# A change to a kernel

A Trainium2 kernel in raw Bass. Each change is traced through the code before it is run; then its result is given, and at the end why.

## The inputs

From the reference program:

~~~python
D_MODEL = 1024
BATCH = 1
SEQ = 512
DEPTH = 2
N_MIXERS = 2
N_HEADS = 16
HEAD_DIM = D_MODEL // N_HEADS
ATTN_WIDTH = N_HEADS * HEAD_DIM
Q_BLOCK = 128
CONV_WIDTH = D_MODEL
CONV_TAPS = 3
PLE_DIM = 256
N_ATTN_LAYERS = (DEPTH + 1) // 2
N_CONV_LAYERS = DEPTH // 2
ATTN_IN_COLS = 4 * ATTN_WIDTH + N_HEADS
CONV_IN_COLS = 4 * CONV_WIDTH
RMS_EPS = 1e-6
kernel_name = "fox_shortconv_interleaved_hybrid"
_drawn_inputs = setup_inputs
def setup_inputs(seed: int = 0) -> dict:
    key = jax.random.key(seed)
    ks = jax.random.split(key, 16)
    f32 = jnp.float32
    d = D_MODEL
    x = jax.random.normal(ks[0], (BATCH, SEQ, d), f32)
    p = jax.random.normal(ks[1], (DEPTH, BATCH, SEQ, PLE_DIM), f32)
    attn_w_in = jax.random.normal(ks[2], (N_ATTN_LAYERS, d, ATTN_IN_COLS), f32) * d ** -0.5
    attn_b_f = jax.random.uniform(ks[3], (N_ATTN_LAYERS, N_HEADS), f32, 1.0, 4.0)
    attn_w_out = jax.random.normal(ks[4], (N_ATTN_LAYERS, ATTN_WIDTH, d), f32) * ATTN_WIDTH ** -0.5
    conv_w_in = jax.random.normal(ks[5], (N_CONV_LAYERS, d, CONV_IN_COLS), f32) * d ** -0.5
    conv_kernel = jax.random.normal(ks[6], (N_CONV_LAYERS, CONV_TAPS, CONV_WIDTH), f32) * CONV_TAPS ** -0.5
    conv_w_out = jax.random.normal(ks[7], (N_CONV_LAYERS, CONV_WIDTH, d), f32) * CONV_WIDTH ** -0.5
    norm_pre = 1.0 + 0.05 * jax.random.normal(ks[8], (DEPTH, d), f32)
    norm_post = 1.0 + 0.05 * jax.random.normal(ks[9], (DEPTH, d), f32)
    pe_norm = 1.0 + 0.05 * jax.random.normal(ks[10], (DEPTH, d), f32)
    pe_w_gate = jax.random.normal(ks[11], (DEPTH, d, d), f32) * d ** -0.5
    pe_w_proj = jax.random.normal(ks[12], (DEPTH, PLE_DIM, d), f32) * PLE_DIM ** -0.5
    return {"x": x, "p": p,
            "attn_w_in": attn_w_in, "attn_b_f": attn_b_f, "attn_w_out": attn_w_out,
            "conv_w_in": conv_w_in, "conv_kernel": conv_kernel, "conv_w_out": conv_w_out,
            "norm_pre": norm_pre, "norm_post": norm_post,
            "pe_norm": pe_norm, "pe_w_gate": pe_w_gate, "pe_w_proj": pe_w_proj}
def setup_inputs(seed=0):
    import zlib
    import numpy as np
    out = dict(_drawn_inputs(seed))
    spreads = {}
    factors = {'pe_norm': 5.23}
    for name, (base, spread) in spreads.items():
        noise = np.random.default_rng([zlib.crc32(name.encode()), seed]).standard_normal(out[name].shape)
        drawn = base * np.exp(spread * noise) if base else spread * noise
        out[name] = __import__('jax').numpy.asarray(drawn.astype(out[name].dtype))
    for name, factor in factors.items():
        out[name] = (out[name] * factor).astype(out[name].dtype)
    return out
~~~

## The kernel

This version passes the check below. Parts that the changes do not touch are left out, as marked.

~~~python
from contextlib import ExitStack
import numpy as np
import concourse.bass as bass
from concourse import mybir
F32 = mybir.dt.float32
F32R = mybir.dt.float32r
ALU = mybir.AluOpType
ACT = mybir.ActivationFunctionType
P = 128
SEQ = 512
D = 1024
KT = D // P
TT = SEQ // P
HEADS = 16
DH = D // HEADS
PAIRS = HEADS // 2
PLE = 256
PLE_KT = PLE // P
TAPS = 3
EPS = 1e-6
MASKED = -1e30
RING = 4
RAW = 2
LOGIT_BUFS = 4
PT_STEP = (TT - 1) * P
PLE_STEPS = KT // 2
WIDE = 2
STEP_QKVZ = 0
TAIL_STEPS = 2 * (KT - 1) + PLE_STEPS
STEP_OUT = [STEP_QKVZ + 4 * PAIRS, STEP_QKVZ + 4 * PAIRS + TAIL_STEPS + 4 * KT]
STEP_PLE = [s + KT - 1 for s in STEP_OUT]
STEP_GATE = [s + PLE_STEPS for s in STEP_PLE]
STEP_CONV = STEP_OUT[0] + TAIL_STEPS
SLOT_QKVZ = 0
SLOT_OUT = [SLOT_QKVZ + 4 * PAIRS, SLOT_QKVZ + 4 * PAIRS + 6 * KT]
SLOT_GATE = [s + KT for s in SLOT_OUT]
SLOT_CONV = SLOT_GATE[0] + KT
SLOTS = SLOT_GATE[1] + KT
PLE_AFTER = 5
F_PART = 32
TR_BANKS = 3
POOL_TILES = [1, 4]
USE_V = 0
USE_T = -8
ACT_H = [0, 3 * KT]
ACT_U = [KT, 4 * KT]
ACT_G = [2 * KT, 5 * KT]
SCORE_AT = {0: 0, 1: 1, 2: 2, 3: 3, 6: 4, 7: 5, 8: 6, 9: 7}
TRANSPOSE_AT = {3: 0, 4: 1, 5: 2, 6: 3, 9: 4, 10: 5, 11: 6, 12: 7}
PV_AT = {8: 0, 13: 1}
SUM_AT = {9: 0, 14: 1}
WEIGHTS_AT = 2
V_AT = 14
GROUPS = 16
BEHIND = 3
def wait(eng, sem, count):
    if not isinstance(count, int) or count > 0:
        eng.wait_ge(sem, count)
def stream(slot):
    return slot + PLE_KT * sum(slot > s + PLE_AFTER for s in SLOT_OUT)
def tile_step(first, m):
    return first + m - (m > WIDE)
def trunk(nc, xT_in, pT_in, weights, f_in, b_f_in, pre_in, post_in, pe_in, taps_in, outT):
    negc_dram = nc.dram_tensor("negc_scratch", [HEADS, SEQ], F32).ap()
    ctx = ExitStack()
    with ctx:
        def sb(name, shape, dt=F32, at=ctx):
            return at.enter_context(nc.sbuf_tensor(name, shape, dt))
        def sem(name):
            return ctx.enter_context(nc.semaphore(name))
        xT = sb("xT", [P, KT, SEQ])
        act_hi = [sb(f"act{i}_hi", [P, KT, SEQ], F32R) for i in range(2)]
        act_lo = [sb(f"act{i}_lo", [P, KT, SEQ], F32R) for i in range(2)]
        w_raw = [sb(f"w_raw{i}", [P, KT, P]) for i in range(RAW)]
# ... lines 75 to 84 left out
        rs = sb("rs", [P, SEQ])
# ... lines 86 to 91 left out
        sq = [sb(f"sq{i}", [P, SEQ], at=norms) for i in range(2)]
        acc = sb("acc", [P, SEQ], at=norms)
# ... lines 94 to 118 left out
        w_ple_hi = sb("w_ple_hi", [P, PLE_KT, D], F32R, late)
        w_ple_lo = sb("w_ple_lo", [P, PLE_KT, D], F32R, late)
# ... lines 121 to 136 left out
        scaled = [sb(f"scaled{i}", [P, SEQ], at=attn) for i in range(2)]
        z_tanh = sb("z_tanh", [P, SEQ], at=attn)
        z_silu = sb("z_silu", [P, SEQ], at=attn)
        q_hi = [[sb(f"q_hi{b}{h}", [P, SEQ], F32R, attn) for h in range(2)] for b in range(2)]
        q_lo = [[sb(f"q_lo{b}{h}", [P, SEQ], F32R, attn) for h in range(2)] for b in range(2)]
# ... lines 142 to 144 left out
        ps_pj = [ctx.enter_context(nc.psum_tensor(f"ps_pj{i}", [P, SEQ], F32)) for i in range(2)]
        ps_sc = [ctx.enter_context(nc.psum_tensor(f"ps_sc{i}", [P, SEQ], F32)) for i in range(2)]
        ps_tr = [ctx.enter_context(nc.psum_tensor(f"ps_tr{i}", [P, SEQ], F32)) for i in range(TR_BANKS)]
        ps_o = ctx.enter_context(nc.psum_tensor("ps_o", [P, SEQ], F32))
# ... lines 149 to 154 left out
        w_loaded = [sem(f"w_loaded{i}") for i in range(RAW)]
        w_hi_done = sem("w_hi_done")
        w_ready = sem("w_ready")
        pj_done = sem("pj_done")
        pj_free = [sem(f"pj_free{i}") for i in range(2)]
# ... lines 160 to 166 left out
        consts = sem("consts")
        mean_ready = sem("mean_ready")
        x_sq = sem("x_sq")
        x_acc = sem("x_acc")
        act_hi_done = sem("act_hi_done")
        act_ready = sem("act_ready")
        f_chain = sem("f_chain")
        f_act = sem("f_act")
        negc_stored = sem("negc_stored")
        bias_loaded = [sem(f"bias_loaded{h}") for h in range(2)]
        bias_ready = [sem(f"bias_ready{h}") for h in range(2)]
        q_hi_done = sem("q_hi_done")
        k_hi_done = sem("k_hi_done")
        qk_ready = sem("qk_ready")
        v_hi_done = sem("v_hi_done")
        z_tanh_done = sem("z_tanh_done")
        sc_done = sem("sc_done")
        logit_ready = sem("logit_ready")
        exp_done = sem("exp_done")
        rec_done = sem("rec_done")
        prob_ready = sem("prob_ready")
        pt_hi_done = sem("pt_hi_done")
        pv_done = sem("pv_done")
        o_half_done = sem("o_half_done")
        o_free = sem("o_free")
# ... lines 192 to 194 left out
        sq_ready = sem("sq_ready")
        acc_done = sem("acc_done")
        acc_hi_done = sem("acc_hi_done")
        acc_ready = sem("acc_ready")
# ... lines 199 to 215 left out
        block = ctx.enter_context(nc.Block())
        def count(c, per, m0, jj):
            return c + per * m0 + 2 * per * jj
        def halved(c, per, m0, jj):
            return (c + per * m0) // 2 + per * jj
        def tr_uses(c, m0, jj):
            return c // TR_BANKS + 9 // TR_BANKS * (m0 + 2 * jj)
        def last_step(slot):
            for l in range(2):
                for first_slot, first in ((SLOT_OUT[l], STEP_OUT[l]), (SLOT_GATE[l], STEP_GATE[l])):
                    m = slot - first_slot
                    if 0 <= m < KT:
                        return tile_step(first, m + (m == WIDE))
            return slot + (TAIL_STEPS - 2 * KT) * (slot >= SLOT_CONV)
        def causal(pt, i):
            part = pt[:, i * P:i * P + PT_STEP * (i + 1)]
            return part.rearrange("p (k c) -> p k c", c=PT_STEP)[:, :, 0:P]
        @block.sync
        def _(sp):
            def load_slot(slot, place):
                wait(sp, w_ready, slot - RAW + 1)
                src = weights[bass.ds(slot, 1), :, :].rearrange("o p (k c) -> p (o k) c", c=P)
                sp.dma_start(w_raw[place % RAW][:], src).then_inc(w_loaded[place % RAW], 16)
            def load_bias(a, h):
                wait(sp, logit_ready, 8 * a - 8 + 4 * h + 4)
                for i in range(TT):
                    n = (i + 1) * P
                    row = negc_dram[bass.ds(2 * a + h, 1), 0:n]
                    sp.dma_start(bias[h][:, i, 0:n], row.to_broadcast([P, n])).then_inc(bias_loaded[h], 16)
# ... lines 245 to 260 left out
            def turn(m):
                load_bias(m, 0)
                load_slot(7 + 4 * m, 7)
                load_bias(m, 1)
                for j in range(8, 11):
                    load_slot(j + 4 * m, j)
# ... lines 267 to 287 left out
        def _(pool):
            nc.gpsimd.memset(ident[:], 0.0).then_inc(consts, 1)
            pool.wait_ge(consts, 1)
            nc.gpsimd.affine_select(out=ident[:], in_=ident[:], compare_op=ALU.not_equal, fill=1.0, base=0,
                                    pattern=[[-1, P]], channel_multiplier=1).then_inc(consts, 1)
            nc.gpsimd.memset(mean_f[:], 1.0 / D).then_inc(consts, 1)
            nc.gpsimd.memset(future[:], 0.0).then_inc(consts, 1)
            pool.wait_ge(consts, 4)
            nc.gpsimd.affine_select(out=future[:], in_=future[:], compare_op=ALU.is_ge, fill=MASKED, base=0,
                                    pattern=[[-1, P]], channel_multiplier=1).then_inc(consts, 1)
            pool.wait_ge(consts, 5)
            def weight_lo(slot, place):
                pool.wait_ge(w_hi_done, slot + stream(place) - place + 1)
                nc.gpsimd.tensor_tensor(w_lo[place % RING][:], w_raw[stream(place) % RAW][:], w_hi[place % RING][:],
                                        ALU.subtract).then_inc(w_ready, 1)
            def ple_weight_lo(l):
                for k in range(PLE_KT):
                    position = SLOT_OUT[l] + l * PLE_KT + PLE_AFTER + 1 + k
                    pool.wait_ge(w_hi_done, position + 1)
                    nc.gpsimd.tensor_tensor(w_ple_lo[:, k], w_raw[position % RAW][:].rearrange("p k c -> p (k c)"),
                                            w_ple_hi[:, k], ALU.subtract).then_inc(w_ready, 1)
            def mask(a, h):
                pool.wait_ge(bias_loaded[h], 64 * a + 64)
                for i in range(TT):
                    diagonal = bias[h][:, i, i * P:(i + 1) * P]
                    nc.gpsimd.tensor_tensor(diagonal, diagonal, future[:], ALU.add).then_inc(bias_ready[h], 1)
            def turn(m):
                weight_lo(3 + 4 * m, 3)
                weight_lo(4 + 4 * m, 4)
                mask(m, 0)
                weight_lo(5 + 4 * m, 5)
                weight_lo(6 + 4 * m, 6)
                mask(m, 1)
            pool.wait_ge(f_hi_done, 1)
            nc.gpsimd.tensor_tensor(f_w[:, :, F_PART:2 * F_PART], f_raw[:], f_w[:, :, 0:F_PART], ALU.subtract
                                    ).then_inc(f_ready, 1)
            for slot in range(3):
                weight_lo(slot, slot)
            with pool.Fori(0, PAIRS) as m:
                turn(m)
            def add_square(n):
                pool.wait_ge(sq_ready, n + 1)
                if n % KT == 0:
                    pool.wait_ge(acc_ready, n // KT + 1)
                    nc.gpsimd.tensor_copy(acc[:], sq[n % 2][:]).then_inc(acc_done, 1)
                else:
                    pool.wait_ge(acc_done, n)
                    nc.gpsimd.tensor_tensor(acc[:], acc[:], sq[n % 2][:], ALU.add).then_inc(acc_done, 1)
            for l in range(2):
                for m in range(KT):
                    weight_lo(SLOT_OUT[l] + m + 3, SLOT_OUT[l] + m + 3)
                    if m + 3 == PLE_AFTER:
                        ple_weight_lo(l)
                    add_square(3 * KT * l + m)
                pool.wait_ge(rs_ready, 3 * l + 2)
                for m in range(KT):
                    for i, tile in enumerate(POOL_TILES):
                        if m == 2 * i:
                            nc.gpsimd.tensor_tensor(t_b[i][:], yT[:, tile, :], rs[:], ALU.mult).then_inc(y_scaled, 1)
                    add_square(3 * KT * l + KT + m)
                    if m == 4:
                        weight_lo(SLOT_GATE[l] + 3, SLOT_GATE[l] + 3)
                for m in range(KT):
                    for slot in ([4, 5] if m == 0 else [m + 5]):
                        if slot < KT + 3 * (l == 0):
# ... lines 353 to 355 left out
                if l == 0:
                    with pool.Fori(0, KT) as m:
                        for j in range(4):
                            weight_lo(4 * m + SLOT_CONV + 3 + j, SLOT_CONV + 3 + j)
        @block.scalar
        def _(act):
            def weight_hi(slot, place):
                position = stream(place)
                act.wait_ge(w_loaded[position % RAW], 16 * (position // RAW + 1) + (16 // RAW) * (slot - place))
                if place >= RING:
                    act.wait_ge(pj_done, last_step(place - RING) + 1 + (slot - place))
                nc.scalar.copy(w_hi[place % RING][:], w_raw[position % RAW][:]).then_inc(w_hi_done, 1)
            def ple_weight_hi(l):
                for k in range(PLE_KT):
                    position = SLOT_OUT[l] + l * PLE_KT + PLE_AFTER + 1 + k
                    act.wait_ge(w_loaded[position % RAW], 16 * (position // RAW + 1))
                    nc.scalar.copy(w_ple_hi[:, k], w_raw[position % RAW][:].rearrange("p k c -> p (k c)")
                                   ).then_inc(w_hi_done, 1)
            act.wait_ge(f_loaded, 16)
            nc.scalar.copy(f_w[:, :, 0:F_PART], f_raw[:]).then_inc(f_hi_done, 1)
            act.wait_ge(g_loaded[0], 16)
            for k in range(KT):
                act.wait_ge(x_loaded[k], 16)
                nc.scalar.activation(act_hi[0][:, k, :], xT[:, k, :], ACT.Copy, scale=g_pre[:, 0, k:k + 1]
                                     ).then_inc(act_hi_done, 1)
                wait(act, x_acc, k - 1)
                nc.scalar.activation(sq[k % 2][:], xT[:, k, :], ACT.Square).then_inc(x_sq, 1)
                if k % 2 == 1 and k < 4:
                    weight_hi(k // 2, k // 2)
            def norm_sum(n):
                if n == 0:
                    act.wait_ge(x_acc, KT)
                else:
                    act.wait_ge(acc_done, KT * n)
                wait(act, st_done, n)
                nc.scalar.copy(acc_hi[:], acc[:]).then_inc(acc_hi_done, 1)
            def norm_root(n):
                act.wait_ge(st_done, n + 1)
                nc.scalar.activation(root[:], ps_o[:, 0:2 * TT:2], ACT.Sqrt, bias=EPS).then_inc(root_done, 1)
            def norm_spread(n):
                act.wait_ge(spread_done, n + 1)
                nc.scalar.copy(rs[:], ps_o[:]).then_inc(rs_ready, 1)
            act.wait_ge(f_done, 1)
            nc.scalar.copy(f_half[:], ps_sc[0][F_PART:F_PART + HEADS, :]).then_inc(f_half_done, 1)
            norm_sum(0)
            weight_hi(2, 2)
            norm_root(0)
            norm_spread(0)
            def score_exp(u, m0, jj):
                act.wait_ge(logit_ready, count(u + 1 - 8, 8, m0, jj))
                b, n = u % LOGIT_BUFS, (u % TT + 1) * P
                nc.scalar.activation(logit[b][:, 0:n], logit[b][:, 0:n], ACT.Exp, scale=-1.0, bias=nmax[:, b:b + 1],
                                     accum_out=rsum[:, b:b + 1]).then_inc(exp_done, 1)
            def pt_round(u, m0, jj):
                n = USE_T + 9 * m0 + u
                act.wait_ge(tr_done, count(USE_T + u + 1, 9, m0, jj))
                if u % TT == 0:
                    wait(act, pv_done, count(u // TT - 2, 2, m0, jj))
                i = u % TT
                nc.scalar.copy(causal(pt_hi, i), ps_tr[n % TR_BANKS][:, 0:(i + 1) * P].rearrange("p (k c) -> p k c", c=P)
                               ).then_inc(pt_hi_done, 1)
            def head_half(h, m0, jj):
                act.wait_ge(pv_done, count(h - 1, 2, m0, jj))
                wait(act, o_free, count(h + 1 - 4, 2, m0, jj))
                own, other = slice(h * DH, h * DH + DH), slice(DH - h * DH, 2 * DH - h * DH)
                nc.scalar.copy(o_half[own, :], ps_o[other, :]).then_inc(o_half_done, 1)
            def turn(m0, jj, project, attend):
                m = m0 + 2 * jj
                b = m0 % 2
                s = STEP_QKVZ + 4 * m0
                for g in range(GROUPS):
                    if attend and g in TRANSPOSE_AT:
                        pt_round(TRANSPOSE_AT[g], m0, jj)
                    if attend and g in SCORE_AT:
                        score_exp(SCORE_AT[g], m0, jj)
                    if g == 1 and attend:
                        act.wait_ge(pj_free[(s - 1) % 2], halved(STEP_QKVZ - 1, 4, m0, jj) + 1)
                        nc.scalar.activation(z_tanh[:], scaled[1][:], ACT.Tanh, scale=0.5
                                             ).then_inc(z_tanh_done, 1)
                    if g in (4, 5) and project:
                        h = g - 4
                        act.wait_ge(pj_free[s % 2], halved(STEP_QKVZ, 4, m0, jj) + 1)
                        for r in range(2):
                            last = nc.scalar.copy(q_hi[b][h][r * DH:r * DH + DH, :], scaled[0][h * DH:h * DH + DH, :])
                        last.then_inc(q_hi_done, 1)
                    if g == 8 and project:
                        act.wait_ge(pj_free[(s + 1) % 2], halved(STEP_QKVZ + 1, 4, m0, jj) + 1)
                        for h in range(2):
                            own = slice(h * DH, h * DH + DH)
                            last = nc.scalar.copy(k_st[b][h][own, :], scaled[1][own, :])
                        last.then_inc(k_hi_done, 1)
                    if g % 4 == WEIGHTS_AT and project:
                        weight_hi(count(3 + g // 4, 4, m0, jj), 3 + 4 * m0 + g // 4)
                    if not attend and g == 3:
                        act.wait_ge(f_chain, 1)
                        nc.scalar.activation(f_ln[:], f_abs[:], ACT.Exp, scale=-1.0).then_inc(f_act, 1)
                        act.wait_ge(f_act, 1)
                        nc.scalar.activation(f_ln[:], f_ln[:], ACT.Ln, bias=1.0).then_inc(f_act, 1)
                    if attend and g in SUM_AT:
                        head_half(SUM_AT[g], m0, jj)
                    if g == V_AT and project:
                        n = USE_V
                        act.wait_ge(tr_done, count(USE_V + 1, 9, m0, jj))
                        wait(act, pv_done, count(0, 2, m0, jj))
                        dst = v_st[:].rearrange("p t (a b c) -> p t a b c", a=2, c=DH)
                        src = ps_tr[n % TR_BANKS][:].rearrange("p (t h c) -> p t h c", h=2, c=DH)
                        for h in range(2):
                            last = nc.scalar.copy(dst[:, :, h, h, :], src[:, :, h, :])
                        last.then_inc(v_hi_done, 1)
                    if attend and g == GROUPS - 1:
                        act.wait_ge(u_ready, m)
                        nc.scalar.copy(act_hi[1][:, bass.ds(m - 1, 1), :], o_u[:].rearrange("p (o c) -> p o c", o=1)
                                       ).then_inc(act_hi_done, 1)
            turn(0, 0, True, False)
            turn(1, 0, True, True)
            with act.Fori(0, (PAIRS - 2) // 2) as jj:
                turn(2, jj, True, True)
                turn(3, jj, True, True)
            turn(PAIRS, 0, False, True)
            def square(n, src):
                wait(act, acc_done, n - 1)
                nc.scalar.activation(sq[n % 2][:], src, ACT.Square).then_inc(sq_ready, 1)
            for l in range(2):
                a_g, a_h = act_hi[l], act_hi[1 - l]
                for m in range(KT):
                    weight_hi(SLOT_OUT[l] + m + 3, SLOT_OUT[l] + m + 3)
                    s = tile_step(STEP_OUT[l], m)
                    if m == WIDE:
                        act.wait_ge(wide_done, 2 * l + 1)
                        bank = ps_wide
                    else:
                        act.wait_ge(pj_done, s + 1)
                        bank = ps_pj[s % 2]
                    square(3 * KT * l + m, bank[:])
                    if m == 0:
                        act.wait_ge(g_loaded[2], 16)
                    last = nc.scalar.activation(yT[:, m, :], bank[:], ACT.Copy, scale=g_post[:, l, m:m + 1])
                    if m != WIDE:
                        last.then_inc(pj_free[s % 2], 1)
                    if m + 3 == PLE_AFTER:
                        ple_weight_hi(l)
                    if m == 6:
                        act.wait_ge(p_loaded, 16 * l + 16)
                        nc.scalar.copy(p_hi[:], p_in[:]).then_inc(p_hi_done, 1)
                norm_sum(3 * l + 1)
                norm_root(3 * l + 1)
                norm_spread(3 * l + 1)
                act.wait_ge(g_loaded[3], 16)
                def ple_copy(m):
                    s = STEP_PLE[l] + m
                    act.wait_ge(pj_done, s + 1)
                    nc.scalar.copy(pleT[:, m, :], ps_pj[s % 2][:]).then_inc(pj_free[s % 2], 1)
                ple_copy(0)
                ple_copy(1)
# ... lines 510 to 518 left out
                def gate_copy(m):
                    wait(act, g_scaled, KT * l + m - 1)
                    if m == WIDE:
                        act.wait_ge(wide_done, 2 * l + 2)
                        nc.scalar.copy(g_raw[m % 2][:], ps_wide[:]).then_inc(g_copied, 1)
                    else:
                        s = tile_step(STEP_GATE[l], m)
                        act.wait_ge(pj_done, s + 1)
                        nc.scalar.copy(g_raw[m % 2][:], ps_pj[s % 2][:]).then_inc(pj_free[s % 2], 1)
                def gate_weight(m):
                    if m < KT + 3 * (l == 0):
                        weight_hi(SLOT_GATE[l] + m, SLOT_GATE[l] + m)
# ... lines 531 to 536 left out
                def gate_next(m):
                    if l == 0 and m >= 0:
                        act.wait_ge(x_new, KT + m + 1)
                        nc.scalar.activation(a_h[:, m, :], xT[:, m, :], ACT.Copy, scale=g_pre[:, 1, m:m + 1]
                                             ).then_inc(act_hi_done, 1)
                        square(2 * KT + m, xT[:, m, :])
                for m in range(KT):
# ... lines 544 to 547 left out
                    act.wait_ge(g_scaled, KT * l + m + 1)
                    nc.scalar.activation(t_b[m % 2][:], t_a[m % 2][:], ACT.Tanh, scale=0.5).then_inc(g_tanh, 1)
                    gate_next(m - 1)
                gate_next(KT - 1)
# ... lines 552 to 566 left out
        def _(dve):
# ... lines 568 to 580 left out
            for k in range(KT):
# ... lines 582 to 586 left out
                if k == 0:
                    nc.vector.tensor_copy(acc[:], sq[0][:]).then_inc(x_acc, 1)
                else:
                    dve.wait_ge(x_acc, k)
                    nc.vector.tensor_tensor(acc[:], acc[:], sq[k % 2][:], ALU.add).then_inc(x_acc, 1)
            dve.wait_ge(f_half_done, 1)
            nc.vector.tensor_tensor(f_x[0][:], ps_sc[0][0:HEADS, :], f_half[:], ALU.add).then_inc(f_self, 1)
            norm(0)
            def f_logits():
                dve.wait_ge(f_self, 1)
                nc.vector.tensor_tensor(f_x[1][:], f_x[0][:], rs[0:HEADS, :], ALU.mult).then_inc(f_self, 1)
                dve.wait_ge(g_loaded[1], 16)
                dve.wait_ge(f_self, 2)
                nc.vector.tensor_scalar(f_x[0][:], f_x[1][:], b_f[:], None, ALU.add).then_inc(f_self, 1)
                dve.wait_ge(f_self, 3)
                nc.vector.scalar_tensor_tensor(f_abs[:], f_x[0][:], -1.0, f_x[0][:], ALU.mult, ALU.max
                                               ).then_inc(f_chain, 1)
            def f_sums():
                dve.wait_ge(f_act, 2)
                nc.vector.scalar_tensor_tensor(f_x[1][:], f_x[0][:], 0.0, f_ln[:], ALU.min, ALU.subtract
                                               ).then_inc(f_chain, 1)
                dve.wait_ge(mean_ready, 2)
                dve.wait_ge(f_chain, 2)
                nc.vector.tensor_tensor_scan(f_negc[:], ones_f[:], f_x[1][:], 0.0, ALU.mult, ALU.subtract
                                             ).then_inc(f_chain, 1)
            def score_logits(u, m0, jj):
                h, i, b, n = u // TT, u % TT, u % LOGIT_BUFS, (u % TT + 1) * P
                dve.wait_ge(sc_done, count(u + 1 - 8, 8, m0, jj))
                if i == 0:
                    dve.wait_ge(bias_ready[h], count(0, 4, m0, jj))
                if u >= LOGIT_BUFS:
                    dve.wait_ge(tr_done, count(USE_T + u - 4 + 1, 9, m0, jj))
                else:
                    wait(dve, tr_done, count(USE_T - 9 + u + 4 + 1, 9, m0, jj))
                nc.vector.memset(gap[:, b:b + 1], 0.0)
                nc.vector.tensor_tensor_reduce(out=logit[b][:, 0:n], in0=ps_sc[u % 2][:, 0:n], in1=bias[h][:, i, 0:n],
                                               scale=-1.0, scalar=3e38, op0=ALU.add, op1=ALU.min,
                                               accum_out=nmax[:, b:b + 1]).then_inc(logit_ready, 1)
            def normalise(u, m0, jj):
                b, n = u % LOGIT_BUFS, (u % TT + 1) * P
                dve.wait_ge(exp_done, count(u + 1 - 8, 8, m0, jj))
                nc.vector.reciprocal(rrec[:, b:b + 1], rsum[:, b:b + 1]).then_inc(rec_done, 1)
                dve.wait_ge(rec_done, count(u + 1 - 8, 8, m0, jj))
                nc.vector.tensor_scalar(logit[b][:, 0:n], logit[b][:, 0:n], rrec[:, b:b + 1], None, ALU.mult
                                        ).then_inc(prob_ready, 1)
            def pt_rest(u, m0, jj):
                n, i = USE_T + 9 * m0 + u, u % TT
                dve.wait_ge(pt_hi_done, count(u + 1 - 8, 8, m0, jj))
                nc.vector.tensor_tensor(causal(pt_lo, i), ps_tr[n % TR_BANKS][:, 0:(i + 1) * P].rearrange("p (k c) -> p k c", c=P),
                                        causal(pt_hi, i), ALU.subtract).then_inc(tr_free[n % TR_BANKS], 1)
            def head_sum(h, m0, jj):
                dve.wait_ge(o_half_done, count(h - 1, 2, m0, jj))
                own = slice(h * DH, h * DH + DH)
                nc.vector.tensor_tensor(o_u[own, :], ps_o[own, :], o_half[own, :], ALU.add).then_inc(o_free, 1)
            def turn(m0, jj, project, attend):
                m = m0 + 2 * jj
                b = m0 % 2
                s = STEP_QKVZ + 4 * m0
                for g in range(GROUPS):
                    for j, at in enumerate((4, 8, 12, 0)):
                        if g == at and (attend if j == 3 else project):
                            step = (s - 1 if j == 3 else s + j) % 2
                            dve.wait_ge(pj_done, count(STEP_QKVZ + (j + 1) % 4, 4, m0, jj))
                            nc.vector.scalar_tensor_tensor(scaled[j % 2][:], ps_pj[step][:], DH ** -0.5 if j == 0 else 1.0,
                                                           rs[:], ALU.mult, ALU.mult).then_inc(pj_free[step], 1)
                    if g == 4 and not attend:
                        f_logits()
                    if g == 6 and not attend:
                        f_sums()
                    if attend and g - 1 in SCORE_AT:
                        normalise(SCORE_AT[g - 1], m0, jj)
                    if attend and g in SCORE_AT:
                        score_logits(SCORE_AT[g], m0, jj)
                    if attend and g in TRANSPOSE_AT:
                        pt_rest(TRANSPOSE_AT[g], m0, jj)
                    if g == 2 and attend:
                        dve.wait_ge(z_tanh_done, m)
                        nc.vector.scalar_tensor_tensor(z_silu[:], z_tanh[:], 1.0, scaled[1][:], ALU.add, ALU.mult)
                    if g in (5, 6) and project:
                        h = g - 5
                        dve.wait_ge(q_hi_done, count(h + 1, 2, m0, jj))
                        for r in range(2):
                            part = slice(h * DH, h * DH + DH)
                            nc.vector.tensor_tensor(q_lo[b][h][r * DH:r * DH + DH, :], scaled[0][part, :],
                                                    q_hi[b][h][part, :], ALU.subtract)
                    if g == 9 and project:
                        dve.wait_ge(k_hi_done, m + 1)
                        for h in range(2):
                            own, other = slice(h * DH, h * DH + DH), slice(DH - h * DH, 2 * DH - h * DH)
                            last = nc.vector.tensor_tensor(k_st[b][h][other, :], scaled[1][own, :],
                                                           k_st[b][h][own, :], ALU.subtract)
                        last.then_inc(qk_ready, 1)
                    if attend and g in SUM_AT:
                        head_sum(SUM_AT[g], m0, jj)
                    if attend and g == GROUPS - 1:
                        dve.wait_ge(o_free, count(0, 2, m0, jj))
                        nc.vector.scalar_tensor_tensor(o_u[:], o_u[:], 0.5, z_silu[:], ALU.mult, ALU.mult
                                                       ).then_inc(u_ready, 1)
                    if g == GROUPS - 1 and project:
                        n = USE_V
                        dve.wait_ge(v_hi_done, m + 1)
                        dst = v_st[:].rearrange("p t (a b c) -> p t a b c", a=2, c=DH)
                        src = ps_tr[n % TR_BANKS][:].rearrange("p (t h c) -> p t h c", h=2, c=DH)
                        for h in range(2):
                            last = nc.vector.tensor_tensor(dst[:, :, h, 1 - h, :], src[:, :, h, :],
                                                           dst[:, :, h, h, :], ALU.subtract)
                        last.then_inc(tr_free[n % TR_BANKS], 1)
                    if attend and g == GROUPS - 1:
                        dve.wait_ge(act_hi_done, m + KT)
                        tile = bass.ds(m - 1, 1)
                        nc.vector.tensor_tensor(act_lo[1][:, tile, :], o_u[:].rearrange("p (o c) -> p o c", o=1),
                                                act_hi[1][:, tile, :], ALU.subtract).then_inc(act_ready, 1)
            turn(0, 0, True, False)
            turn(1, 0, True, True)
# ... lines 701 to 705 left out
            def chain(ins):
                ins.then_inc(v_self, 1)
                chained[0] += 1
                return chained[0]
            for l in range(2):
                a_g, a_h = (act_hi[l], act_lo[l]), (act_hi[1 - l], act_lo[1 - l])
                dve.wait_ge(p_hi_done, l + 1)
                nc.vector.tensor_tensor(p_lo[:], p_in[:], p_hi[:], ALU.subtract).then_inc(p_ready, 1)
                norm(3 * l + 1)
                links = {}
# ... lines 716 to 734 left out
                def gate_rest(m):
                    if l == 0 and m >= 0:
                        dve.wait_ge(act_hi_done, ACT_H[1] + m + 1)
                        nc.vector.scalar_tensor_tensor(a_h[1][:, m, :], xT[:, m, :], g_pre[:, 1, m:m + 1],
                                                       a_h[0][:, m, :], ALU.mult, ALU.subtract
                                                       ).then_inc(act_ready, 1)
# ... lines 741 to 801 left out
        def _(pe):
# ... lines 803 to 811 left out
            def transposes(n, tiles):
                for t, tile in enumerate(tiles):
                    last = nc.tensor.transpose(ps_tr[n % TR_BANKS][:, t * P:(t + 1) * P], tile, ident[:])
                last.then_inc(tr_done, 1)
# ... lines 816 to 824 left out
            def norm_spread(n):
                pe.wait_ge(r_row_done, n + 1)
                for t in range(TT):
                    last = nc.tensor.transpose(ps_o[:, t * P:(t + 1) * P], r_row[:, t, :], ident[:])
                last.then_inc(spread_done, 1)
# ... lines 830 to 852 left out
            def turn(m0, jj, project, attend):
                b = m0 % 2
                for g in range(GROUPS):
                    j = g // 4
                    s = STEP_QKVZ + 4 * m0 + j
                    if attend and g in TRANSPOSE_AT:
                        u = TRANSPOSE_AT[g]
                        pe.wait_ge(prob_ready, count(u + 1 - 8, 8, m0, jj))
                        wait(pe, tr_free[(USE_T + u) % TR_BANKS], tr_uses(USE_T + u, m0, jj))
                        transposes(USE_T + u, [logit[u % LOGIT_BUFS][:, k * P:(k + 1) * P] for k in range(u % TT + 1)])
                    if g == V_AT and project:
                        sv = STEP_QKVZ + 4 * m0 + 2
                        pe.wait_ge(pj_free[sv % 2], halved(STEP_QKVZ + 2, 4, m0, jj) + 1)
                        wait(pe, tr_free[USE_V % TR_BANKS], tr_uses(USE_V, m0, jj))
                        transposes(USE_V, [scaled[0][:, t * P:(t + 1) * P] for t in range(TT)])
                    if attend and g in SCORE_AT:
                        u = SCORE_AT[g]
                        h, i = u // TT, u % TT
                        if g == 0:
                            pe.wait_ge(qk_ready, count(0, 1, m0, jj))
                        if m0 == 1 and g == 0:
                            pe.wait_ge(f_chain, 1)
                        wait(pe, logit_ready, count(u - 8 - 1, 8, m0, jj))
                        queries, keys = slice(i * P, (i + 1) * P), slice(0, (i + 1) * P)
                        nc.tensor.matmul(ps_sc[u % 2][:, keys], q_hi[1 - b][h][:, queries], k_st[1 - b][h][:, keys],
                                         start=True, stop=False)
                        nc.tensor.matmul(ps_sc[u % 2][:, keys], q_lo[1 - b][h][:, queries], k_st[1 - b][h][:, keys],
                                         start=False, stop=True).then_inc(sc_done, 1)
                    if project and (m0 > 0 or j >= 2):
                        if g % 4 == 0:
                            pe.wait_ge(w_ready, count(SLOT_QKVZ + j + 1, 4, m0, jj))
                            wait(pe, pj_free[s % 2], halved(STEP_QKVZ + j, 4, m0, jj))
                        k = 2 * (g % 4)
                        end = products(ps_pj[s % 2], s, act0, [k, k + 1], 0, KT - 1)
                        if g % 4 == 3:
                            end.then_inc(pj_done, 1)
                    elif not project and g < 2 * (KT - 1):
                        j, k = g // (KT - 1), g % (KT - 1)
                        s = STEP_OUT[0] + j
                        if k == 0:
                            pe.wait_ge(w_ready, SLOT_OUT[0] + j + 1)
                            pe.wait_ge(pj_free[s % 2], s // 2)
                        if j == 0:
                            pe.wait_ge(act_ready, ACT_U[0] + k + 1)
                        products(ps_pj[s % 2], SLOT_OUT[0] + j, act1, [k], 0, KT - 1)
                    if attend and g in PV_AT:
                        h = PV_AT[g]
                        n = USE_T + 4 * h + 3
                        pe.wait_ge(tr_free[n % TR_BANKS], tr_uses(n, m0, jj) + 1)
                        wait(pe, o_free, count(h - 2, 2, m0, jj))
                        for k in range(TT):
                            cols = slice(k * PT_STEP + k * P, k * PT_STEP + SEQ)
                            v = v_st[:, k, h * P:(h + 1) * P]
                            nc.tensor.matmul(ps_o[:, k * P:SEQ], v, pt_hi[:, cols], start=k == 0, stop=False)
                            last = nc.tensor.matmul(ps_o[:, k * P:SEQ], v, pt_lo[:, cols], start=False,
                                                    stop=k == TT - 1)
                        last.then_inc(pv_done, 1)
            turn(0, 0, True, False)
            turn(1, 0, True, True)
# ... lines 912 to 915 left out
            def weights_ready(slot, more=0):
                pe.wait_ge(w_ready, stream(slot) + 1 + more)
            def step(s, slot, a, tiles, from_k=0, between={}):
                weights_ready(slot)
                pe.wait_ge(pj_free[s % 2], s // 2)
                for k in range(from_k, KT):
                    if k in between:
                        between[k]()
                    pe.wait_ge(act_ready, tiles + k + 1)
                    end = products(ps_pj[s % 2], slot, a, [k], 0, KT - 1)
                end.then_inc(pj_done, 1)
            def side_by_side(s, slot, a, tiles, wide=False, between={}, from_k=0):
                for k in range(from_k, KT):
# ... lines 929 to 931 left out
                    for j in range(2):
                        if k == 0:
                            weights_ready(slot + j)
                            pe.wait_ge(pj_free[(s + j) % 2], (s + j) // 2)
                        end = products(ps_pj[(s + j) % 2], slot + j, a, [k], 0, KT - 1)
                        if k == KT - 1:
                            end.then_inc(pj_done, 1)
                    if wide:
                        if k == 0:
                            weights_ready(slot + WIDE)
                        end = products(ps_wide, slot + WIDE, a, [k], 0, KT - 1)
                        if k == KT - 1:
                            end.then_inc(wide_done, 1)
            for l in range(2):
                a_u, a_g = (act1, act0) if l == 0 else (act0, act1)
                if l == 0:
                    weights_ready(SLOT_OUT[l] + WIDE)
                    products(ps_wide, SLOT_OUT[l] + WIDE, a_u, range(KT - 1), 0, KT - 1)
                side_by_side(STEP_OUT[l], SLOT_OUT[l], a_u, ACT_U[l], True, from_k=(KT - 1) * (1 - l))
                for m in range(WIDE + 1, KT):
                    step(tile_step(STEP_OUT[l], m), SLOT_OUT[l] + m, a_u, ACT_U[l])
                pe.wait_ge(p_ready, l + 1)
                def ple_tile(bank, m):
                    w = [(w_ple_hi[:, k, m * P:(m + 1) * P], w_ple_lo[:, k, m * P:(m + 1) * P])
                         for k in range(PLE_KT)]
                    return products(bank, 0, (p_hi, p_lo), range(PLE_KT), 0, PLE_KT - 1, w)
                for m in range(PLE_STEPS, KT):
                    ple_tile(ps_ple[m - PLE_STEPS], m)
                    if m == KT - 2:
                        norm_sum(3 * l + 1)
                norm_spread(3 * l + 1)
                for m in range(PLE_STEPS):
                    s = STEP_PLE[l] + m
                    pe.wait_ge(pj_free[s % 2], s // 2)
                    ple_tile(ps_pj[s % 2], m).then_inc(pj_done, 1)
                side_by_side(STEP_GATE[l], SLOT_GATE[l], a_g, ACT_G[l], True,
                             {KT - 1: lambda: norm_sum(3 * l + 2)})
# ... lines 969 to 971 left out
                if l == 0:
                    side_by_side(STEP_CONV, SLOT_CONV, act1, ACT_H[1],
                                 between={KT - 2: lambda: norm_sum(3), KT - 1: lambda: norm_spread(3)})
                    def conv_steps(m, js):
                        for j in js:
                            s, slot = STEP_CONV + j, SLOT_CONV + j
                            weights_ready(slot, 4 * m)
                            pe.wait_ge(pj_free[s % 2], 2 * m + s // 2)
                            end = products(ps_pj[s % 2], slot, act1, range(KT), 0, KT - 1)
                            end.then_inc(pj_done, 1)
                    conv_steps(0, [2, 3])
                    with pe.Fori(1, KT) as m:
                        conv_steps(m, range(4))
def slots(w):
    n = w.shape[1] // P
    return w.reshape(KT, P, n, P).transpose(2, 1, 0, 3).reshape(n, P, D)
def weight_stream(attn_w_in, attn_w_out, conv_w_in, conv_w_out, pe_w_gate, pe_w_proj):
    qkvz = slots(attn_w_in[0][:, :4 * D]).reshape(4, PAIRS, P, D).transpose(1, 0, 2, 3).reshape(4 * PAIRS, P, D)
    bchz = slots(conv_w_in[0]).reshape(4, KT, P, D)
    chbz = bchz[[1, 2, 0, 3]].transpose(1, 0, 2, 3).reshape(4 * KT, P, D)
    tails = [[slots(w[0])[:PLE_AFTER + 1], pe_w_proj[i].reshape(PLE_KT, P, D), slots(w[0])[PLE_AFTER + 1:],
              slots(pe_w_gate[i])] for i, w in enumerate((attn_w_out, conv_w_out))]
    return np.concatenate([qkvz, *tails[0], chbz, *tails[1]])
def kernel(**inputs):
    import concourse.bacc as bacc
    from concourse.bass_utils import run_bass_kernel_spmd
    a = {name: np.asarray(value) for name, value in inputs.items()}
    by_feature = lambda v: v.reshape(-1, KT, P).transpose(2, 0, 1)
    arrays = {
        "in_xT": a["x"][0].T.reshape(KT, P, SEQ),
        "in_pT": a["p"][:, 0].transpose(0, 2, 1).reshape(2, PLE_KT, P, SEQ).transpose(0, 2, 1, 3),
        "in_weights": weight_stream(a["attn_w_in"], a["attn_w_out"], a["conv_w_in"], a["conv_w_out"],
                                    a["pe_w_gate"], a["pe_w_proj"]),
        "in_f_weights": np.pad(a["attn_w_in"][0][:, 4 * D:].reshape(KT, P, HEADS).transpose(1, 0, 2),
                               ((0, 0), (0, 0), (0, F_PART - HEADS))),
        "in_b_f": a["attn_b_f"].reshape(HEADS, 1),
        "in_norm_pre": by_feature(a["norm_pre"]),
        "in_norm_post": by_feature(a["norm_post"]),
        "in_pe_norm": by_feature(a["pe_norm"]),
        "in_taps": by_feature(a["conv_kernel"][0]),
    }
    arrays = {name: np.ascontiguousarray(value) for name, value in arrays.items()}
    nc = bacc.Bacc("TRN2", target_bir_lowering=False, num_devices=1)
    args = [nc.dram_tensor(name, v.shape, mybir.dt.from_np(v.dtype), kind="ExternalInput").ap()
            for name, v in arrays.items()]
    out = nc.dram_tensor("out_0", (KT, P, SEQ), F32, kind="ExternalOutput").ap()
    trunk(nc, *args, out)
    result = run_bass_kernel_spmd(nc, [arrays], core_ids=[0])
    return result.results[0]["out_0"].reshape(D, SEQ).T.reshape(1, SEQ, D)
~~~

## The check

Each version is built for the chip and then run in the instruction-level simulator with its race detector on. The run must end, and the outputs must be finite and agree with the reference within bounds. A version can fail by a data race, a semaphore race, a deadlock, NaN or inf, wrong values, a read of memory that it has not written, or a refusal by the build. The simulator fills memory that was never written with NaN and refuses most reads of bytes that still belong to an earlier tile. The race detector takes semaphore waits and drains, with what follows from them, as order. Queue order serves between TensorE's matmuls and transposes, except in the row-tile case below; on another engine it does not order a compute instruction's write after an earlier compute instruction's read, whatever the distance. It also counts as data races, when nothing orders them, two engines on one PSUM bank and 32-partition quadrant, reads included; two matmuls from different row tiles of one tiling mode into one bank and quadrant; and two Pool instructions in which different Q7 cores both read or both write the same 16 partitions, the cores being counted from each operand's start partition. A wait on an engine's compute instruction covers its earlier compute instructions. Most reads of SBUF or PSUM bytes last written under another tensor's name are refused, padding included.

## Change 1, to the kernel above

~~~diff
--- before.py
+++ after.py
@@ -36,7 +36,7 @@
 SLOT_GATE = [s + KT for s in SLOT_OUT]
 SLOT_CONV = SLOT_GATE[0] + KT
 SLOTS = SLOT_GATE[1] + KT
-PLE_AFTER = 5
+PLE_AFTER = [6, 8]
 F_PART = 32
 TR_BANKS = 3
 POOL_TILES = [1, 4]
@@ -57,7 +57,9 @@
     if not isinstance(count, int) or count > 0:
         eng.wait_ge(sem, count)
 def stream(slot):
-    return slot + PLE_KT * sum(slot > s + PLE_AFTER for s in SLOT_OUT)
+    return slot + sum(slot > s + after for s in SLOT_OUT for after in PLE_AFTER)
+def ple_stream(l, k):
+    return stream(SLOT_OUT[l] + PLE_AFTER[k]) + 1
 def tile_step(first, m):
     return first + m - (m > WIDE)
 def trunk(nc, xT_in, pT_in, weights, f_in, b_f_in, pre_in, post_in, pe_in, taps_in, outT):
@@ -176,6 +178,7 @@
         bias_loaded = [sem(f"bias_loaded{h}") for h in range(2)]
         bias_ready = [sem(f"bias_ready{h}") for h in range(2)]
         q_hi_done = sem("q_hi_done")
+        q_lo_done = sem("q_lo_done")
         k_hi_done = sem("k_hi_done")
         qk_ready = sem("qk_ready")
         v_hi_done = sem("v_hi_done")
@@ -300,12 +303,11 @@
                 pool.wait_ge(w_hi_done, slot + stream(place) - place + 1)
                 nc.gpsimd.tensor_tensor(w_lo[place % RING][:], w_raw[stream(place) % RAW][:], w_hi[place % RING][:],
                                         ALU.subtract).then_inc(w_ready, 1)
-            def ple_weight_lo(l):
-                for k in range(PLE_KT):
-                    position = SLOT_OUT[l] + l * PLE_KT + PLE_AFTER + 1 + k
-                    pool.wait_ge(w_hi_done, position + 1)
-                    nc.gpsimd.tensor_tensor(w_ple_lo[:, k], w_raw[position % RAW][:].rearrange("p k c -> p (k c)"),
-                                            w_ple_hi[:, k], ALU.subtract).then_inc(w_ready, 1)
+            def ple_weight_lo(l, k):
+                position = ple_stream(l, k)
+                pool.wait_ge(w_hi_done, position + 1)
+                nc.gpsimd.tensor_tensor(w_ple_lo[:, k], w_raw[position % RAW][:].rearrange("p k c -> p (k c)"),
+                                        w_ple_hi[:, k], ALU.subtract).then_inc(w_ready, 1)
             def mask(a, h):
                 pool.wait_ge(bias_loaded[h], 64 * a + 64)
                 for i in range(TT):
@@ -326,18 +328,15 @@
             with pool.Fori(0, PAIRS) as m:
                 turn(m)
             def add_square(n):
-                pool.wait_ge(sq_ready, n + 1)
-                if n % KT == 0:
-                    pool.wait_ge(acc_ready, n // KT + 1)
-                    nc.gpsimd.tensor_copy(acc[:], sq[n % 2][:]).then_inc(acc_done, 1)
-                else:
+                if n % KT > 0:
+                    pool.wait_ge(sq_ready, n - n // KT)
                     pool.wait_ge(acc_done, n)
                     nc.gpsimd.tensor_tensor(acc[:], acc[:], sq[n % 2][:], ALU.add).then_inc(acc_done, 1)
             for l in range(2):
                 for m in range(KT):
                     weight_lo(SLOT_OUT[l] + m + 3, SLOT_OUT[l] + m + 3)
-                    if m + 3 == PLE_AFTER:
-                        ple_weight_lo(l)
+                    if m + 3 in PLE_AFTER:
+                        ple_weight_lo(l, PLE_AFTER.index(m + 3))
                     add_square(3 * KT * l + m)
                 pool.wait_ge(rs_ready, 3 * l + 2)
                 for m in range(KT):
@@ -365,12 +364,11 @@
                 if place >= RING:
                     act.wait_ge(pj_done, last_step(place - RING) + 1 + (slot - place))
                 nc.scalar.copy(w_hi[place % RING][:], w_raw[position % RAW][:]).then_inc(w_hi_done, 1)
-            def ple_weight_hi(l):
-                for k in range(PLE_KT):
-                    position = SLOT_OUT[l] + l * PLE_KT + PLE_AFTER + 1 + k
-                    act.wait_ge(w_loaded[position % RAW], 16 * (position // RAW + 1))
-                    nc.scalar.copy(w_ple_hi[:, k], w_raw[position % RAW][:].rearrange("p k c -> p (k c)")
-                                   ).then_inc(w_hi_done, 1)
+            def ple_weight_hi(l, k):
+                position = ple_stream(l, k)
+                act.wait_ge(w_loaded[position % RAW], 16 * (position // RAW + 1))
+                nc.scalar.copy(w_ple_hi[:, k], w_raw[position % RAW][:].rearrange("p k c -> p (k c)")
+                               ).then_inc(w_hi_done, 1)
             act.wait_ge(f_loaded, 16)
             nc.scalar.copy(f_w[:, :, 0:F_PART], f_raw[:]).then_inc(f_hi_done, 1)
             act.wait_ge(g_loaded[0], 16)
@@ -473,8 +471,12 @@
                 turn(3, jj, True, True)
             turn(PAIRS, 0, False, True)
             def square(n, src):
-                wait(act, acc_done, n - 1)
-                nc.scalar.activation(sq[n % 2][:], src, ACT.Square).then_inc(sq_ready, 1)
+                if n % KT == 0:
+                    act.wait_ge(acc_ready, n // KT + 1)
+                    nc.scalar.activation(acc[:], src, ACT.Square).then_inc(acc_done, 1)
+                else:
+                    wait(act, acc_done, n - 1)
+                    nc.scalar.activation(sq[n % 2][:], src, ACT.Square).then_inc(sq_ready, 1)
             for l in range(2):
                 a_g, a_h = act_hi[l], act_hi[1 - l]
                 for m in range(KT):
@@ -492,8 +494,8 @@
                     last = nc.scalar.activation(yT[:, m, :], bank[:], ACT.Copy, scale=g_post[:, l, m:m + 1])
                     if m != WIDE:
                         last.then_inc(pj_free[s % 2], 1)
-                    if m + 3 == PLE_AFTER:
-                        ple_weight_hi(l)
+                    if m + 3 in PLE_AFTER:
+                        ple_weight_hi(l, PLE_AFTER.index(m + 3))
                     if m == 6:
                         act.wait_ge(p_loaded, 16 * l + 16)
                         nc.scalar.copy(p_hi[:], p_in[:]).then_inc(p_hi_done, 1)
@@ -642,17 +644,25 @@
                 m = m0 + 2 * jj
                 b = m0 % 2
                 s = STEP_QKVZ + 4 * m0
+                def scale(j):
+                    bank = (s + j) % 2
+                    dve.wait_ge(pj_done, count(STEP_QKVZ + j + 1, 4, m0, jj))
+                    nc.vector.scalar_tensor_tensor(scaled[j % 2][:], ps_pj[bank][:], DH ** -0.5 if j == 0 else 1.0,
+                                                   rs[:], ALU.mult, ALU.mult).then_inc(pj_free[bank], 1)
                 for g in range(GROUPS):
-                    for j, at in enumerate((4, 8, 12, 0)):
-                        if g == at and (attend if j == 3 else project):
-                            step = (s - 1 if j == 3 else s + j) % 2
-                            dve.wait_ge(pj_done, count(STEP_QKVZ + (j + 1) % 4, 4, m0, jj))
-                            nc.vector.scalar_tensor_tensor(scaled[j % 2][:], ps_pj[step][:], DH ** -0.5 if j == 0 else 1.0,
-                                                           rs[:], ALU.mult, ALU.mult).then_inc(pj_free[step], 1)
+                    if g == 0 and attend:
+                        scale(-1)
+                    if g == 4 and project:
+                        scale(0)
                     if g == 4 and not attend:
                         f_logits()
-                    if g == 6 and not attend:
+                        scale(1)
                         f_sums()
+                    if g == 8 and project and attend:
+                        scale(1)
+                    if g == 12 and project:
+                        dve.wait_ge(q_lo_done, m + 1)
+                        scale(2)
                     if attend and g - 1 in SCORE_AT:
                         normalise(SCORE_AT[g - 1], m0, jj)
                     if attend and g in SCORE_AT:
@@ -667,8 +677,10 @@
                         dve.wait_ge(q_hi_done, count(h + 1, 2, m0, jj))
                         for r in range(2):
                             part = slice(h * DH, h * DH + DH)
-                            nc.vector.tensor_tensor(q_lo[b][h][r * DH:r * DH + DH, :], scaled[0][part, :],
-                                                    q_hi[b][h][part, :], ALU.subtract)
+                            last = nc.vector.tensor_tensor(q_lo[b][h][r * DH:r * DH + DH, :], scaled[0][part, :],
+                                                           q_hi[b][h][part, :], ALU.subtract)
+                        if h == 1:
+                            last.then_inc(q_lo_done, 1)
                     if g == 9 and project:
                         dve.wait_ge(k_hi_done, m + 1)
                         for h in range(2):
@@ -989,9 +1001,13 @@
     qkvz = slots(attn_w_in[0][:, :4 * D]).reshape(4, PAIRS, P, D).transpose(1, 0, 2, 3).reshape(4 * PAIRS, P, D)
     bchz = slots(conv_w_in[0]).reshape(4, KT, P, D)
     chbz = bchz[[1, 2, 0, 3]].transpose(1, 0, 2, 3).reshape(4 * KT, P, D)
-    tails = [[slots(w[0])[:PLE_AFTER + 1], pe_w_proj[i].reshape(PLE_KT, P, D), slots(w[0])[PLE_AFTER + 1:],
-              slots(pe_w_gate[i])] for i, w in enumerate((attn_w_out, conv_w_out))]
-    return np.concatenate([qkvz, *tails[0], chbz, *tails[1]])
+    tails = []
+    for i, w in enumerate((attn_w_out, conv_w_out)):
+        tail = list(slots(w[0])) + list(slots(pe_w_gate[i]))
+        for k in reversed(range(PLE_KT)):
+            tail.insert(PLE_AFTER[k] + 1, pe_w_proj[i][k * P:(k + 1) * P])
+        tails.append(np.stack(tail))
+    return np.concatenate([qkvz, tails[0], chbz, tails[1]])
 def kernel(**inputs):
     import concourse.bacc as bacc
     from concourse.bass_utils import run_bass_kernel_spmd
~~~

### Trace

1. The hunks, in order.
   - `PLE_AFTER` goes from 5 to `[6, 8]`. `stream` counts both insertions and `ple_stream` is new.
   - A new semaphore `q_lo_done`.
   - `ple_weight_lo` and `ple_weight_hi` take one k each: w_ple_hi/lo[:, k], w_raw, w_hi_done, w_ready.
   - `add_square` skips n % 8 == 0 and waits `sq_ready` for `n - n // KT`. `square` writes `acc` from ScalarE at n % 8 == 0, after `acc_ready`, and increments `acc_done`.
   - Callers pick tiles m = 3 and m = 5 for the PLE weights.
   - DVE `turn`: scaling moves into `scale(j)`. The first turn's `scale(1)` and `f_sums` move to g = 4, and `scale(2)` waits on `q_lo_done`.
   - q_lo's last subtraction increments `q_lo_done`.
   - The host builds tails by insertion.

2. Stream positions, with S = SLOT_OUT[0] = 32. slot S+6 is at S+6. ple_stream(0,0) = S+7. Slot S+7 is at S+8 and slot S+8 at S+9. ple_stream(0,1) = S+9+1 = S+10, and slot S+9 is at S+11. The host inserts k = 1 at index 9 and then k = 0 at index 7, giving 0..6, p0, 7, 8, p1, 9. The two orders agree. `tail.insert` takes `[P, D]` blocks, the same shape as a slot. For l = 1 both insertions of the first tail add 2, as before.

3. Do ScalarE and Pool consume in that order? At m = 3 comes slot S+6 and then p0; at m = 4, S+7; at m = 5, S+8 and then p1; at m = 6, S+9. Both engines follow this, so w_hi_done and w_ready count stream positions. Load S+10 waits for w_ready ≥ S+9, which is slot S+7's remainder at Pool m = 4, so there is no cycle. The tail loop of the loads is left out; `load_slot` itself waits `slot - RAW + 1`.

4. The accumulation. square(0) waits acc_ready 1, writes `acc` and makes acc_done 1. add_square(1) waits sq_ready 1 - 0 = 1 and acc_done 1. add_square(7) makes acc_done 8. For n = 9 the sq_ready wait is 9 - 1 = 8: squares 1..7 and 9 give 8. For n = 39, the last one, it is 39 - 4 = 35, which also fits.

5. Does ScalarE overwrite `acc` too early, or do two engines race on acc_done? square(8) waits acc_ready 2. By its name and its former Pool use, that follows norm_sum(1), which ScalarE starts after acc_done 8; the vector side is left out. The increment to 9 therefore follows the eighth. sq reuse: square(9) waits acc_done 8, so add 7 has read sq[1]; square(10) waits 9, and sq[0] was last read by add 6. Closed on the printed lines.

6. The DVE turn, first trip. At g = 4: scale(0) with pj_done 1, f_logits, scale(1) with pj_done 2, f_sums. The f_act 2 that f_sums needs comes from ScalarE g = 3, which waits for f_chain 1, already issued by f_logits, and then for its own f_act 1. No cycle. ScalarE's q_hi at g = 4 waits for scale(0), issued earlier. PE's step 3 needs pj_free[1] ≥ 1, which scale(1) gives sooner than before.

7. Is scaled[0] overwritten under q_lo's reads? Moving scale(1) ahead of q_lo removes the former indirect order through k_hi_done in turn 0. The line `dve.wait_ge(q_lo_done, m + 1)` replaces it. q_lo_done rises once per projecting turn: m = 0 gives 1, m = 7 gives 8. scale(-1) in turn 1 overwrites scaled[1] after k's subtraction at g = 9. DVE's v_hi_done wait at g = 15 follows scale(2) through PE and ScalarE, and a wait on scale(2) covers the earlier subtraction. In later turns, DVE's own rec_done waits lie between z_silu at g = 2 and scale(1) at g = 8. Closed.

8. Who orders PE's reads of w_ple_lo[:, 1] after Pool's write? Formerly both PLE blocks preceded slot S+7, so `weights_ready(slot)` at S+7 waited for S+10 increments, both blocks included. Now stream(S+7) + 1 = S+9, which covers p0 (the increment numbered S+8) but not p1 (numbered S+11). The next explicit weight wait on PE is for gate slot S+8, in side_by_side after the PLE tiles.

9. Can p_ready supply the order? `pe.wait_ge(p_ready, l + 1)` comes from DVE, which prints only a wait on p_hi_done before p_lo. p_hi is copied by ScalarE at m = 6, after p1's high copy at m = 5, so w_ple_hi[:, 1] is covered. The remainder is Pool's, so ScalarE's waits up to m = 6 must be examined.
   - weight_hi(S+9) waits for load S+11, whose issue waits w_ready ≥ S+11-2+1 = S+10. That is slot S+8's remainder, just before p1's.
   - square(6) waits acc_done 5: square 0 plus adds 1..4. add_square(4) is in Pool's m = 4, while p1's remainder is in m = 5.
   - pj_done is PE's own progress, and p_loaded is a load with no evident tie to Pool p1.

   Only at m = 7 does weight_hi(S+10) wait for load S+12, hence w_ready S+11. That is after p_hi, so it does not help p_ready.

10. PE's remaining waits. step for m = 7 has s = STEP_OUT + 6 and needs the bank freed by tile m = 5's yT copy. That copy precedes even p1's high copy. act_ready is from the attention phase. `norm_sum(3 * l + 1)` on PE, which depends on all eight squares, is called only at m == KT - 2, after ple_tile for m = 4, 5 and 6. Those calls pass w_ple_lo[:, k] for k = 0 and 1. The body of `products` is left out, but it receives the lo slice as an operand and takes no PLE-position argument to wait for (its slot is 0).

11. Consequence: Pool's `tensor_tensor(w_ple_lo[:, 1], ...)` and PE's ple_tile(4) reads are unordered, in both layers. The Trainium skill's overview states that engines run in parallel and synchronize only through semaphores. If Pool is late, PE would read stale bytes in layer 0 or old weights in layer 1. If Pool is early the values are right, but nothing orders the pair.

12. Weighing. The stream order, the accumulation counts and the scaled buffers close. The missing order on w_ple_lo[:, 1] holds on every schedule by semaphore reasoning, whereas a stale value needs an unlucky timing. The forecast is a data race between Pool's PLE remainder and TensorE's first PLE tile.

Verdict before the run: it fails with a data race (chance of passing: 7 in 100).

### Result

The version failed with a data race.

~~~text
RaceCondition: Single-core race (core 0)
READ(w_ple_lo) without proper synchronization with prior op WRITE(w_ple_lo) which is Pool instruction #122, but this READ is only synchronized with Pool instructions through #121.
Prior Instruction I-376 :  PL TensorTensor wait:S[w_hi_done]>=43 out=[dt.float32r@w_ple_lo_set+1024:[[2048, 128], [1, 1024]]] in=[dt.float32@w_raw0_set:[[1024, 128], [1, 1024]], dt.float32r@w_ple_hi_set+1024:[[2048, 128], [1, 1024]]] op=AluOpType.subtract  update:S[w_ready]++1
Current Instruction I-3597 :  PE Matmult out=[dt.float32@ps_sc0_set:[[512, 128], [1, 512]]] in=[dt.float32r@p_hi_set+512:[[1024, 128], [1, 512]], dt.float32r@w_ple_lo_set+1536:[[2048, 128], [1, 128]]] start_tensor_calc=False stop_tensor_calc=True tile_size=(128, 128) tile_position=(0, 0) 
~~~

## Trying a fix

Step 8 found this: Pool #122 writes `w_ple_lo[:, 1]` after `w_hi_done` 43, or S+11, while I-3597 reads offset 1536, k = 1, tile 4. Order through #121 matches step 9's S+10. PE needs `w_ready` 43 first, and layer 1's equivalent.

~~~diff
--- before.py
+++ after.py
@@ -964,4 +964,5 @@
                     step(tile_step(STEP_OUT[l], m), SLOT_OUT[l] + m, a_u, ACT_U[l])
                 pe.wait_ge(p_ready, l + 1)
+                pe.wait_ge(w_ready, ple_stream(l, PLE_KT - 1) + 1)
                 def ple_tile(bank, m):
                     w = [(w_ple_hi[:, k, m * P:(m + 1) * P], w_ple_lo[:, k, m * P:(m + 1) * P])
~~~

`ple_stream(l, PLE_KT - 1) + 1` is 43 in layer 0 and follows `stream` in layer 1, so the second PLE remainder precedes every `ple_tile`. Pool reaches it at m = 5 and needs only squares from output tiles that TensorE has already issued, so no cycle appears. Later `w_ready` increments come from Pool in order. The remaining risk is a later fault that this race hid, in the new `acc_done` accumulation or in left-out lines. Chance of passing: 90 in 100.

The patched version passed the check.

The run confirms that the added wait orders Pool's second remainder before TensorE's PLE tiles; the patched version was not run on a chip. It cures the fault and keeps the change, but also holds back the k = 0 products. The forecast's "needs only squares" is false: that remainder also waits `pool.wait_ge(w_hi_done, position + 1)`, hence ScalarE's copy and a load. The loop that issues the tail's loads is left out, so that no cycle runs through it rests on the passing run. The printed lines show no other place to mend.

## Why change 1 failed

The deciding rule is in the Trainium skill's architecture page: engines run in parallel and synchronize only through semaphores. Before the change, both projection blocks of layer 0 sat at positions 38 and 39, and slot 39's `weights_ready` waited for 42, past their increments 39 and 40. A chip would be exposed as well: with Pool late, TensorE would multiply stale bytes.

The trace in hindsight. Steps 8 to 10 decided it for layer 0; the first result confirms that no left-out wait covered the first PLE tile.

Step 10 is false for layer 1: "act_ready is from the attention phase". There `ACT_U[1]` is `4 * KT` and `a_u` is `act0`, filled after the first tail, beside the conv steps. Step 11's "in both layers" was counted for layer 0 only, and the message shows only the layer 0 pair; the layer 1 race was never shown by a run.

Step 5 rested on the left-out vector side of `acc_ready`. The patched version keeps those lines and passes, which settles that doubt, along with `scaled` and `q_lo_done`. No second fault showed.

To carry over. When blocks in a shared stream move later, recount for each consumer whether the slot wait that covered them by position still reaches their increment number; a ready signal from another operand need not cover the last engine that writes.
